# Conditioned block: two feed-forward layers around attention and a state-space mixer

A Trainium2 kernel in raw Bass, and a series of changes to it. Each change is traced through the code, then its result is given.

The kernel runs one block on one core, with a separate instruction stream per engine and explicit semaphores between them. The sync queue streams weight units through the three-slot `raw` ring; ScalarE and VectorE split each into a high and a low part, and the tensor engine multiplies three of the four products into PSUM banks. Alongside, nine modulation chunks are accumulated by `ada_unit` on VectorE (two shares of the second stay apart in `ada_parts`), summed over partitions by `ada_sum` on the tensor engine and stored in `mod` by `ada_take`, counted by `ada_ready`, `ada_summed` and `mod_ready`. The tensor engine also forms the means for the norms, the attention scores and values and the state-space products. Buffers such as `work`, `scratch` and the PSUM banks are reused from phase to phase, so every reuse rests on a semaphore count or on the order of one engine's queue.

## The inputs

The reference program's inputs, by name, type and shape:

~~~text
x: float32 [1, 256, 1024]
c: float32 [1, 1024]
w_ada: float32 [1, 1024, 9216]
b_ada: float32 [1, 9216]
ffn1_norm_pre: float32 [1, 1024]
ffn1_w_in: float32 [1, 1024, 5632]
ffn1_w_out: float32 [1, 2816, 1024]
ffn1_norm_post: float32 [1, 1024]
mix_norm_pre: float32 [1, 1024]
w_in_mix: float32 [1, 1024, 11296]
rel_bias: float32 [32, 8]
conv_w: float32 [1, 4, 4096]
conv_b: float32 [1, 4096]
dt_bias: float32 [1, 32]
a_log: float32 [1, 32]
d_skip: float32 [1, 32]
ssm_norm_w: float32 [1, 2048]
proj_a: float32 [1, 1024, 1024]
proj_b: float32 [1, 2048, 1024]
w_out_mix: float32 [1, 1024, 1024]
mix_norm_post: float32 [1, 1024]
ffn2_norm_pre: float32 [1, 1024]
ffn2_w_in: float32 [1, 1024, 5632]
ffn2_w_out: float32 [1, 2816, 1024]
ffn2_norm_post: float32 [1, 1024]
~~~

## The kernel

This version passes the check below. Parts that the changes do not touch are left out, as marked.

~~~python
from contextlib import ExitStack
import numpy as np
import concourse.bass as bass
from concourse import mybir
ALU = mybir.AluOpType
ACT = mybir.ActivationFunctionType
F32 = mybir.dt.float32
F32R = mybir.dt.float32r
AX_X = mybir.AxisListType.X
P = 128
T = 256
D = 1024
KT = D // P
H = 8
HID = 2816
INNER = 2048
SH = 32
G = 8
HG = SH // G
HP = INNER // SH
TAPS = 4
BUCKETS = 32
EPS = 1e-6
NEG = -1e30
MODS = 9
COL_Q, COL_K, COL_V = 0, D, 2 * D
COL_Z = 3 * D
COL_X = COL_Z + INNER
COL_B = COL_X + INNER
COL_C = COL_B + G * P
COL_DT = COL_C + G * P
COL_GA = COL_DT + SH
COL_GB = COL_GA + D
SH1, SC1, G1, SHM, SCM, GM, SH2, SC2, G2 = range(MODS)
PAIRS = HID // (2 * P)
RAW = 3
GR = 2 * RAW
U_F1IN = 0
U_F1OUT = U_F1IN + 2 * PAIRS
U_QKV = U_F1OUT + PAIRS
U_SSD = U_QKV + 12
U_GA = U_SSD + 3 * G
U_PA = U_GA + 4
U_PB = U_PA + 4
U_GB = U_PB + 8
U_WO = U_GB + 4
U_F2IN = U_WO + 4
U_F2OUT = U_F2IN + 2 * PAIRS
UNITS = U_F2OUT + PAIRS
def build(nc, x, c, w_ada, b_ada, norms, ffn_in, ffn_out, w_in_mix, rel_bias, conv_w, conv_b,
          dt_bias, a_log, d_skip, ssm_norm_w, proj_a, proj_b, w_out_mix,
          k_ident, k_flip, k_mask, k_onehot, k_causal, bias_rows, out):
    with ExitStack() as ctx:
        def sb(name, shape, dt=F32):
            return ctx.enter_context(nc.sbuf_tensor(name, shape, dt))
        def sem(name):
            return ctx.enter_context(nc.semaphore(name))
        ps = ctx.enter_context(nc.psum_tensor("ps", [P, 8, 512], F32))
# ... lines 59 to 62 left out
        u_low = sb("u_low", [P, KT, T], F32R)
        in_high = sb("in_high", [P, 24, T], F32R)
        in_low = sb("in_low", [P, 24, T], F32R)
        hT = sb("hT", [P, KT, T])
        work = sb("work", [P, KT, T])
        ada_ring = sb("ada_ring", [P, 2, 2048])
        ada_acc = sb("ada_acc", [P, D])
        ada_acc1 = raw[:, 2, 0:D]
        ada_parts = raw[:, 1].rearrange("p (j n) -> p j n", j=2)
        scratch = sb("scratch", [P, 5632])
        ident = sb("ident", [P, P])
        flip = sb("flip", [P, P])
        mask = sb("mask", [P, 384])
        ones = sb("ones", [P, P])
        ones_d = sb("ones_d", [P, P])
        ones_g = sb("ones_g", [P, P])
        par1 = sb("par1", [P, P])
        par2 = sb("par2", [P, TAPS, 32])
        par3 = sb("par3", [P, 48])
# ... lines 82 to 113 left out
        probsT = scratch[:, 4864:5632].rearrange("p (h k) -> p h k", h=2)
        conv = scratch[:, 0:1024].rearrange("p (c t) -> p c t", c=4)
        ssm_z = scratch[:, 1024:1536]
        yg = scratch[:, 1536:2048].rearrange("p (c t) -> p c t", c=2)
        decay = scratch[:, 2048:3584].rearrange("p (h t) -> p h t", h=HG)
        cbm = scratch[:, 3584:3968]
        xdt = scratch[:, 4096:4608].rearrange("p (s h d) -> p s h d", s=2, h=HG)
        gsq = scratch[:, 4608:5120].rearrange("p (c t) -> p c t", c=2)
        rms_g = scratch[:, 5120:5376]
        newton = scratch[:, 5376:5632]
        out_tok = scratch[:, 0:2048].rearrange("p (b s d) -> p b s d", b=4, s=2)
        ada_acc_sh2 = scratch[:, 0:1024]
        ada_acc_g2 = scratch[:, 1024:2048]
        gate_b = scratch[:, 0:1024].rearrange("p (r n) -> p r n", r=2)
        raw_loaded = [sem(f"raw_loaded{i}") for i in range(RAW)]
        high_ready, low_ready, used = sem("high_ready"), sem("low_ready"), sem("used")
        const_loaded, par_loaded, x_loaded = sem("const_loaded"), sem("par_loaded"), sem("x_loaded")
        c_loaded, c_turned, part_done = sem("c_loaded"), sem("c_turned"), sem("part_done")
        small_loaded, ones_set = sem("small_loaded"), sem("ones_set")
        onehot_loaded, bias_made, bias_copied, bias_stored, hankel_loaded, toep_turned, toep_ready = (
            sem("onehot_loaded"), sem("bias_made"), sem("bias_copied"), sem("bias_stored"),
# ... lines 135 to 171 left out
        GA_BANK = (0, 1, 5, 6)
        block = ctx.enter_context(nc.Block())
        def granule(n, g):
            return (2 * n + g) % GR
        def split_count(n, g, i, step):
            return 2 * n + g + 1 + 2 * step * i
        @block.sync
        def _(sp):
            def load(n, parts, i=0, step=0):
                if n >= RAW:
                    sp.wait_ge(low_ready, 2 * (n - RAW) + 2 + 2 * step * i)
                for dst, src in parts:
                    sp.dma_start(dst, src).then_inc(raw_loaded[n % RAW], 16)
            def halves(n):
                return [raw[:, n % RAW, g * 1024:(g + 1) * 1024] for g in range(2)]
            def col_unit(n, w, at, i=0, step=0):
                load(n, [(dst.rearrange("p (k n) -> p k n", k=4),
                          w[512 * g:512 * g + 512, bass.ds(at, 256)].rearrange("(k p) n -> p k n", p=P))
                         for g, dst in enumerate(halves(n))], i, step)
            def row_unit(n, w, at, i=0, step=0):
                load(n, [(dst, w[bass.ds(at + P * g, P), :]) for g, dst in enumerate(halves(n))], i, step)
            with nc.allow_non_contiguous_dma(reason="small"):
                sp.dma_start(ident[:], k_ident).then_inc(const_loaded, 16)
                sp.dma_start(par[0:8, 0, :], c.rearrange("a (r n) -> (a r) n", n=P)).then_inc(c_loaded, 16)
                sp.dma_start(work[:].rearrange("p k t -> p (k t)").rearrange("p (s d) -> p s d", s=2),
                             x[0].rearrange("(s p) d -> p s d", p=P)).then_inc(x_loaded, 16)
                sp.dma_start(par[8:80, 0, :], b_ada.rearrange("a (r n) -> (a r) n", n=P)).then_inc(par_loaded, 16)
                for m, g in enumerate(norms):
                    sp.dma_start(par[80 + 8 * m:88 + 8 * m, 0, :],
# ... lines 201 to 216 left out
            def ffn(f, u_in, u_out):
                w_in, w_out = ffn_in[f], ffn_out[f]
                def pair(p, i=0):
                    col_unit(u_in + 2 * p, w_in, 256 * p + 768 * i, i, 6)
                    if f == 0 and p == 0:
                        small_loads()
                        sp.wait_ge(parts_summed, 1)
                    col_unit(u_in + 2 * p + 1, w_in, HID + 256 * p + 768 * i, i, 6)
                pair(0)
                if f == 0:
                    sp.wait_ge(ada_summed, 2)
                pair(1)
                with sp.Fori(0, (PAIRS - 2) // 3) as i:
                    for p in range(2, 5):
                        pair(p, i)
                with sp.Fori(0, PAIRS // 3) as i:
                    for u in range(3):
                        row_unit(u_out + u, w_out, 256 * u + 768 * i, i, 3)
                for u in range(PAIRS // 3 * 3, PAIRS):
                    row_unit(u_out + u, w_out, 256 * u)
# ... lines 237 to 260 left out
                sp.wait_ge(out_copied, b + 1)
                sp.dma_start(out[0, :, 256 * b:256 * b + 256].rearrange("(s p) d -> p s d", p=P),
                             out_tok[:, b]).then_inc(stored, 16)
            sp.wait_ge(stored, 4 * 16)
        @block.gpsimd
        def _(pool):
            pool.memset(eps[:], EPS).then_inc(ones_set, 1)
            pool.memset(ones[:], 1.0).then_inc(ones_set, 1)
            pool.memset(ones_d[:], 1.0 / D).then_inc(ones_set, 1)
            pool.memset(ones_g[:], 1.0 / (HG * HP)).then_inc(ones_set, 1)
            def ada_src(chunk, k2):
                return w_ada[0][k2 * 256:(k2 + 1) * 256, bass.ds(chunk * D, D)].rearrange("(k p) n -> p k n", p=P)
            for j in range(8):
                if j >= 4:
                    pool.wait_ge(ada_used, j - 3)
                dst = ada_ring[:, j % 4, :] if j % 4 < 2 else scratch[:, (j % 4 - 2) * 2048:(j % 4 - 1) * 2048]
                pool.dma_start(dst.rearrange("p (k n) -> p k n", k=2), ada_src((SC1, SH1)[j // 4], j % 4)).then_inc(
                    ada_loaded[j % 4], 16)
            def ada_load(ch, j):
                pool.wait_ge(ada_used, 4 * ch + j - 1)
                pool.dma_start(ada_ring[:, j % 2, :].rearrange("p (k n) -> p k n", k=2),
                               ada_src(ch, j)).then_inc(ada_loaded[j % 2], 16)
            def add_part(f):
                for b in range(2):
                    pool.wait_ge(term_ready, KT * f + 2 * b + 2)
                    pool.tensor_tensor(hT[:, 2 * b:2 * b + 2, :], hT[:, 2 * b:2 * b + 2, :],
                                       work[:, 2 * b:2 * b + 2, :], ALU.add).then_inc(h_early, 1)
                if f == 2:
                    return
                m = 2 * f + 2
                for b in range(2):
                    pool.wait_ge(squared, 4 * m + b + 1)
                    pool.tensor_tensor(work[:, 2 * b, :], work[:, 2 * b, :], work[:, 2 * b + 1, :],
                                       ALU.add).then_inc(pair_early, 1)
                pool.wait_ge(pair_early, 2 * m)
                pool.tensor_tensor(work[:, 0, :], work[:, 0, :], work[:, 2, :], ALU.add).then_inc(quad_early, 1)
            with pool.Fori(G1, SC2) as ch:
                for j in range(4):
# ... lines 299 to 303 left out
            ada_load(SC2, 3)
            pool.wait_ge(const_loaded, 16)
            pool.wait_ge(dt_done, 1)
            pool.tensor_copy(sel, ident[0:SH, 0:HG].unsqueeze(2).to_broadcast([SH, HG, P])).then_inc(sel_ready, 1)
            def y_gate(g):
                pool.wait_ge(y_skip, g + 1)
                pool.wait_ge(z_silu, g + 1)
                pool.tensor_tensor(yg, yg, ssm_z.rearrange("p (c t) -> p c t", c=2), ALU.mult).then_inc(y_gated, 1)
            def g_sum(g):
                pool.wait_ge(g_squared, g + 1)
                pool.tensor_tensor(gsq[:, 0, :], gsq[:, 0, :], gsq[:, 1, :], ALU.add).then_inc(g_summed, 1)
            def g_low(g):
                pool.wait_ge(g_hi, g + 1)
                pool.tensor_tensor(in_low[:, bass.ds(8 + 2 * g, 2), :], gsq,
                                   in_high[:, bass.ds(8 + 2 * g, 2), :].bitcast(F32), ALU.subtract).then_inc(g_lo, 1)
            def ssm(g):
                pool.wait_ge(ssd_cum, g)
                pool.tensor_copy(sel, ident[0:SH, bass.ds(HG * g, HG)].unsqueeze(2).to_broadcast([SH, HG, P])
                                 ).then_inc(sel_ready, 1)
# ... lines 323 to 339 left out
        def _(act):
            def split(n, i=0, step=0, halves=(0, 1)):
                if n >= UNITS:
                    return
                act.wait_ge(raw_loaded[n % RAW], 32 * (n // RAW + 1) + 32 * (step // RAW) * i)
                for g in halves:
                    if 2 * n + g >= GR:
                        act.wait_ge(used, split_count(n, g, i, step) - GR)
                    nc.scalar.activation(w_high[:, granule(n, g), :], raw[:, n % RAW, g * 1024:(g + 1) * 1024],
                                         ACT.Copy).then_inc(high_ready, 1)
            act.dma_start(rel_tab[:], rel_bias).then_inc(onehot_loaded, 16)
            act.dma_start(onehot, k_onehot).then_inc(onehot_loaded, 16)
            act.dma_start(causal, k_causal).then_inc(onehot_loaded, 16)
            act.wait_ge(c_turned, 1)
            nc.scalar.activation(cs[:], ps[:, 4, 0:KT], ACT.Silu).then_inc(cs_ready, 1)
# ... lines 355 to 368 left out
            def shift(f):
                if f == 0:
                    act.wait_ge(mod_ready, 2)
                for k in range(KT):
                    act.wait_ge(scaled, KT * f + k + 1)
                    nc.scalar.activation(u_high[:, k, :], work[:, k, :], ACT.Identity,
                                         bias=mod[:, 3 * f, k:k + 1]).then_inc(u_hi, 1)
            def after_part(f, bank, last=False):
                for b in range(4):
                    if b < 3:
                        act.wait_ge(part_done, 3 * f + b + 1)
                    else:
                        act.wait_ge(used, 2 * (U_QKV, U_F2IN, UNITS)[f])
                    nc.scalar.activation(work[:, 2 * b:2 * b + 2, :],
                                         ps[:, bank + b, :].rearrange("p (k t) -> p k t", k=2),
# ... lines 384 to 393 left out
            def ffn(f, u_in, u_out):
                def pair(p, i=0):
# ... lines 396 to 399 left out
                    if f == 0 and p == 0:
                        act.wait_ge(par_turned, 3)
                    nc.scalar.activation(silu_a[:, p % 3, :], ps[:, 2 * (p % 3), :], ACT.Silu).then_inc(silu_done, 1)
                    act.wait_ge(s_done, PAIRS * f + p + 1 + 3 * i)
# ... lines 404 to 432 left out
                nc.scalar.activation(dts[:, 3], dts[:, 2], ACT.Ln, bias=1.0).then_inc(dt_act, 1)
            def turn_copy(i):
                act.wait_ge(probs_turned, i + 1)
                nc.scalar.activation(probsT, ps[:, 5:7, 0:384], ACT.Copy).then_inc(probsT_ready, 1)
            def o_split(i):
                act.wait_ge(pv_done, i + 1)
                nc.scalar.activation(in_high[:, bass.ds(2 * i, 2), :],
                                     ps[:, 7, :].rearrange("p (h q) -> p h q", h=2), ACT.Copy).then_inc(o_hi, 1)
            def attention(i, first):
                n, r = U_QKV, (0 if first else i)
                split(n + 3, r, 3)
                act.wait_ge(used, 2 * n + 2 + 6 * r)
                nc.scalar.activation(qT, ps[:, 0, :].rearrange("p (h q) -> p h q", h=2), ACT.Copy,
                                     scale=float(P) ** -0.5).then_inc(q_copied, 1)
                if first:
                    dt_chain()
                split(n + 4, r, 3)
                if not first:
                    turn_copy(i - 1)
                split(n + 5, r, 3)
                act.wait_ge(used, 2 * n + 6 + 6 * r)
                nc.scalar.activation(vT, ps[:, 2, :].rearrange("p (h q) -> p h q", h=2),
                                     ACT.Copy).then_inc(v_copied, 1)
                if first:
                    act.wait_ge(cum_turned, 1)
                    nc.scalar.activation(cum_high[:], ps[0:SH, 6, 0:T], ACT.Copy).then_inc(cum_hi, 1)
                else:
                    o_split(i - 1)
                act.wait_ge(max_ready, i + 1)
                for j in range(4):
                    part = probs[:, j % 2, 0:256] if j < 2 else probs[:, j % 2, 256:384]
                    ins = nc.scalar.activation(part, part, ACT.Exp, bias=nmax[:, j:j + 1],
                                               accum_out=rsum[:, j:j + 1])
                ins.then_inc(exp_done, 1)
# ... lines 467 to 537 left out
            act.wait_ge(bias_copied, 1)
            act.dma_start(bias_rows, causal).then_inc(bias_stored, 16)
            split(0)
            shift(0)
# ... lines 542 to 546 left out
            act.wait_ge(ada_used, 8)
            act.dma_start(hankel, bass.AP(bias_rows.tensor, 0, [[1, P], [384, H], [1, T]])).then_inc(hankel_loaded, 16)
            ffn(0, U_F1IN, U_F1OUT)
            after_part(0, 4)
# ... lines 551 to 593 left out
            shift(2)
            ffn(1, U_F2IN, U_F2OUT)
            after_part(2, 4, last=True)
            for b in range(4):
                act.wait_ge(out_turned, b + 1)
                nc.scalar.activation(out_tok[:, b], ps[:, b, :].rearrange("p (s d) -> p s d", s=2),
                                     ACT.Copy).then_inc(out_copied, 1)
        @block.vector
        def _(dve):
            done = [0]
            def after(ins):
                done[0] += 1
                ins.then_inc(own, 1)
                dve.wait_ge(own, done[0])
            def split(n, i=0, step=0, halves=(0, 1)):
                if n >= UNITS:
                    return
                for g in halves:
                    dve.wait_ge(high_ready, split_count(n, g, i, step))
                    dve.tensor_tensor(w_low[:, granule(n, g), :], raw[:, n % RAW, g * 1024:(g + 1) * 1024],
                                      w_high[:, granule(n, g), :].bitcast(F32), ALU.subtract).then_inc(low_ready, 1)
            def ada_unit(ch, j, i=0):
                acc = {1: ada_acc1, SH2: ada_acc_sh2, G2: ada_acc_g2}.get(ch, ada_acc[:])
                if ch < 2:
                    slot, count = j, 16 * (ch + 1)
                else:
                    slot = j % 2
                    count = 16 * (2 + 2 * (ch - 2) + j // 2 + 1) + 32 * i
                src = ada_ring[:, slot, :] if slot < 2 else scratch[:, (slot - 2) * 2048:(slot - 1) * 2048]
                dve.wait_ge(ada_loaded[slot], count)
                if j == 0 and ch >= 2 and ch not in (SH2, G2):
                    dve.wait_ge(ada_summed, ch + i)
                step = 8 * ch + 2 * j + 8 * i
                if ch == 1:
                    step -= min(j, 2)
                elif ch > 1:
                    step -= 2
                for k in range(1 if ch == 1 and j < 2 else 2):
                    part, col = src[:, k * D:(k + 1) * D], cs[:, 2 * j + k:2 * j + k + 1]
                    if j == 0 and k == 0:
                        ins = dve.tensor_scalar(acc, part, col, None, ALU.mult)
                    else:
                        dve.wait_ge(ada_step, step)
                        ins = dve.scalar_tensor_tensor(out=acc, in0=part, scalar=col, in1=acc,
                                                       op0=ALU.mult, op1=ALU.add)
                    ins.then_inc(ada_step, 1)
                    step = step + 1
                dve.wait_ge(ada_step, step)
                if ch == 1 and j < 2:
                    dve.wait_ge(ada_scaled, j + 1)
                dve.sem_inc(ada_used, 1)
                if j == 3:
                    dve.sem_inc(ada_ready, 1)
            def ada_take(ch, bank, i=0, nth=None):
                dve.wait_ge(ada_summed, (ch if nth is None else nth) + 1 + i)
                dve.tensor_tensor(mod[:, bass.ds(ch + i, 1), :].rearrange("p a k -> p (a k)"), ps[:, bank, 0:KT],
                                  par1[:, bass.ds(KT + KT * ch + KT * i, KT)], ALU.add).then_inc(mod_ready, 1)
            def gain(m):
                return par1[:, 80 + 8 * m:88 + 8 * m]
            def make_scale_in(f):
                dve.wait_ge(mod_ready, 3 * f + 2 if f else 1)
                after(dve.scalar_tensor_tensor(out=scale_in[:, f, :], in0=mod[:, 3 * f + 1, :], scalar=1.0,
                                               in1=gain(2 * f), op0=ALU.add, op1=ALU.mult))
            def make_scale_out(f):
                dve.wait_ge(mod_ready, 3 * f + 3)
                after(dve.scalar_tensor_tensor(out=scale_out[:, f, :], in0=mod[:, 3 * f + 2, :],
                                               scalar=1.0 if f == 1 else 0.5, in1=gain(2 * f + 1),
                                               op0=ALU.mult, op1=ALU.mult))
            def add_squares(m):
                for q, pair, quad in ((0, pair_early, quad_early), (1, pair_late, quad_late)):
                    if q == 0 and m % 2 == 0:
                        continue
                    for b in (2 * q, 2 * q + 1):
                        dve.wait_ge(squared, 4 * m + b + 1)
                        dve.tensor_tensor(work[:, 2 * b, :], work[:, 2 * b, :], work[:, 2 * b + 1, :],
                                          ALU.add).then_inc(pair, 1)
                    dve.wait_ge(pair, 2 * m)
                    dve.tensor_tensor(work[:, 4 * q, :], work[:, 4 * q, :], work[:, 4 * q + 2, :],
                                      ALU.add).then_inc(quad, 1)
# ... lines 673 to 676 left out
            def in_norm(f):
                if f:
                    add_squares(2 * f)
                    make_rms(2 * f)
                def low(k):
                    dve.wait_ge(u_hi, KT * f + k + 1)
                    dve.scalar_tensor_tensor(out=u_low[:, k, :], in0=work[:, k, :], scalar=mod[:, 3 * f, k:k + 1],
                                             in1=u_high[:, k, :].bitcast(F32), op0=ALU.add,
                                             op1=ALU.subtract).then_inc(u_lo, 1)
                for k in range(KT):
                    dve.scalar_tensor_tensor(out=work[:, k, :], in0=hT[:, k, :], scalar=scale_in[:, f, k:k + 1],
                                             in1=rms[:], op0=ALU.mult, op1=ALU.mult).then_inc(scaled, 1)
                    if f and k >= 2:
                        low(k - 2)
                if f:
                    low(KT - 2)
                    low(KT - 1)
                    return
                split(0, halves=(0,))
                ada_take(SH1, 7, nth=1)
                for k in range(KT):
                    low(k)
                    if k == 3:
                        split(0, halves=(1,))
            def scale_part(f, bank):
                if f == 2:
                    add_squares(5)
                make_rms(2 * f + 1)
                for k in range(KT):
                    dve.scalar_tensor_tensor(out=work[:, k, :],
                                             in0=ps[:, bank + k // 2, T * (k % 2):T * (k % 2) + T],
                                             scalar=scale_out[:, f, k:k + 1], in1=rms[:], op0=ALU.mult,
                                             op1=ALU.mult).then_inc(term_ready, 1)
                    if k in (5, 7):
                        dve.wait_ge(term_ready, KT * f + k + 1)
                        dve.tensor_tensor(hT[:, k - 1:k + 1, :], hT[:, k - 1:k + 1, :], work[:, k - 1:k + 1, :],
                                          ALU.add).then_inc(h_late, 1)
            def ffn(f, u_in, u_out):
# ... lines 715 to 746 left out
                if f == 1:
# ... lines 748 to 751 left out
                    for u in range(end, PAIRS):
                        split(u_out + u + 3)
                    return
                ada_after = {2: [(SH2, 0)], 3: [(SH2, 1)], 4: [(SH2, 2)], 5: [(SH2, 3)]}
                for u in range(PAIRS - 1):
                    split(u_out + u + 3)
                    if u == 2:
                        make_scale_out(0)
                        make_scale_in(1)
                    for ch, j in ada_after.get(u, ()):
                        ada_unit(ch, j)
                add_squares(1)
            def turn_copy(i):
                dve.wait_ge(probs_turned, i + 1)
                dve.tensor_copy(v_tok, ps[:, 7, :].rearrange("p (h s d) -> p h s d", h=2, s=2)).then_inc(v_ready, 1)
            def o_split(i):
                dve.wait_ge(o_hi, i + 1)
                dve.tensor_tensor(in_low[:, bass.ds(2 * i, 2), :], ps[:, 7, :].rearrange("p (h q) -> p h q", h=2),
                                  in_high[:, bass.ds(2 * i, 2), :].bitcast(F32), ALU.subtract).then_inc(o_lo, 1)
            def dt_chain():
# ... lines 772 to 778 left out
                dve.scalar_tensor_tensor(out=dts[:, 2], in0=dt[:], scalar=-1.0,
                                         in1=aexp[:].unsqueeze(1).to_broadcast([P, 2, SH]), op0=ALU.mult,
                                         op1=ALU.mult).then_inc(dt_ready, 1)
            def attention(i, first):
                n, r = U_QKV, (0 if first else i)
                split(n + 3, r, 3)
                if first:
                    dt_chain()
                    ada_unit(SC2, 0)
                split(n + 4, r, 3)
                dve.wait_ge(used, 2 * n + 4 + 6 * r)
                dve.tensor_copy(kTt, ps[:, 1, :].rearrange("p (h q) -> p h q", h=2)).then_inc(k_copied, 1)
                if not first:
                    turn_copy(i - 1)
                if first:
                    ada_unit(SC2, 1)
                split(n + 5, r, 3)
                if first:
                    dve.wait_ge(cum_done, 1)
                    dve.tensor_copy(cum[:], ps[:, 5, 2 * SH:4 * SH].rearrange("p (s h) -> p s h", s=2)
                                    ).then_inc(cum_copied, 1)
                    dve.wait_ge(toep_ready, 4)
                dve.wait_ge(scores_done, i + 1)
                dve.tensor_tensor(probs[:, :, 0:256], ps[:, 3:5, 0:256], toep[:, bass.ds(2 * i, 2), :],
                                  ALU.add).then_inc(softmax_step, 1)
                dve.tensor_tensor(probs[:, :, 256:384], ps[:, 3:5, 256:384], toep[:, bass.ds(2 * i, 2), 128:256],
                                  ALU.add).then_inc(softmax_step, 1)
                dve.wait_ge(softmax_step, 7 * i + 2)
                dve.tensor_reduce(rsum[:, 0:2], probs[:, :, 0:256], AX_X, ALU.max).then_inc(softmax_step, 1)
                dve.tensor_reduce(rsum[:, 2:4], probs[:, :, 256:384], AX_X, ALU.max).then_inc(softmax_step, 1)
                dve.wait_ge(softmax_step, 7 * i + 4)
                dve.tensor_scalar(nmax[:], rsum[:], -1.0, None, ALU.mult).then_inc(max_ready, 1)
                if first:
                    dve.wait_ge(cum_hi, 1)
                    dve.tensor_tensor(cum_low[:], ps[0:SH, 6, 0:T], cum_high[:].bitcast(F32),
                                      ALU.subtract).then_inc(cum_lo, 1)
                else:
                    o_split(i - 1)
                dve.wait_ge(exp_done, i + 1)
                dve.reciprocal(rsum[:], rsum[:]).then_inc(softmax_step, 1)
                dve.wait_ge(softmax_step, 7 * i + 5)
                dve.tensor_tensor(probs[:, :, 0:256], probs[:, :, 0:256],
                                  rsum[:, 0:2].unsqueeze(2).to_broadcast([P, 2, 256]),
                                  ALU.mult).then_inc(softmax_step, 1)
                dve.tensor_tensor(probs[:, :, 256:384], probs[:, :, 256:384],
                                  rsum[:, 2:4].unsqueeze(2).to_broadcast([P, 2, 128]),
                                  ALU.mult).then_inc(softmax_step, 1)
                dve.wait_ge(softmax_step, 7 * i + 7)
                dve.sem_inc(probs_ready, 1)
                if first:
                    ada_unit(SC2, 2)
                    ada_unit(SC2, 3)
# ... lines 831 to 901 left out
            for j in range(4):
                ada_unit(0, j)
            dve.wait_ge(par_turned, 1)
            dve.tensor_copy(par1[:], ps[:, 4, 0:P]).then_inc(par_copied, 1)
            ada_unit(1, 0)
# ... lines 907 to 916 left out
            split(1)
            dve.wait_ge(par_turned, 3)
            dve.tensor_copy(par2[:].rearrange("p t r -> p (t r)"), ps[:, 4, P:2 * P]).then_inc(par_copied, 1)
            dve.tensor_copy(par3[:], ps[:, 4, 2 * P:2 * P + 48]).then_inc(par_copied, 1)
            split(2)
            dve.wait_ge(dtw_hi, 1)
            dve.tensor_tensor(dtw_low, dtw[:], dtw_high.bitcast(F32), ALU.subtract).then_inc(dtw_lo, 1)
            ffn(0, U_F1IN, U_F1OUT)
            scale_part(0, 4)
            in_norm(1)
            split(U_QKV + 2)
            ada_take(GM, 2)
            ada_take(SH2, 3)
            make_scale_out(1)
            attention(0, True)
            with dve.Fori(1, H // 2) as i:
                attention(i, False)
            ssm(0)
            ssm(1)
            with dve.Fori(2, G) as g:
                ssm(g)
            g_norm(G - 2)
# ... lines 939 to 983 left out
        def _(pe):
            def three(out, k_high, k_low, x_high, x_low, start, stop):
                pe.matmul(out, k_high, x_high, start=start, stop=False, skip_group_check=True)
                pe.matmul(out, k_high, x_low, start=False, stop=False, skip_group_check=True)
                return pe.matmul(out, k_low, x_high, start=False, stop=stop, skip_group_check=True)
            def col_unit(n, bank, i=0, step=0, fresh=None):
                for g in range(2):
                    pe.wait_ge(low_ready, split_count(n, g, i, step))
                    wh = w_high[:, granule(n, g), :].rearrange("p (k n) -> p k n", k=4)
                    wl = w_low[:, granule(n, g), :].rearrange("p (k n) -> p k n", k=4)
# ... lines 994 to 1001 left out
                    ins.then_inc(used, 1)
            def row_unit(n, bank, kt, first, last, i=0, step=0, completes=False):
                for g in range(2):
                    pe.wait_ge(low_ready, split_count(n, g, i, step))
                    for m in range(8):
                        at = slice(P * m, P * m + P)
# ... lines 1008 to 1015 left out
            def mean(m, bank):
                for q in range(2):
                    pe.wait_ge((quad_early, quad_late)[q], m)
                    ins = pe.matmul(ps[:, bank, 0:T], ones_d[:], work[:, 4 * q, :], start=(q == 0), stop=(q == 1),
                                    skip_group_check=True)
                ins.then_inc(mean_done, 1)
            def ada_sum(ch, bank, i=0):
                acc = {1: ada_acc1, SH2: ada_acc_sh2, G2: ada_acc_g2}.get(ch, ada_acc[:])
                if ch == 1:
                    for j in range(2):
                        pe.wait_ge(ada_scaled, j + 1)
                        for k in range(KT):
                            ins = pe.matmul(ps[:, bank, k:k + 1], ada_parts[:, j, P * k:P * k + P], ones[:, 0:1],
                                            start=(j == 0 and k == 0), stop=False, skip_group_check=True)
                    ins.then_inc(parts_summed, 1)
                pe.wait_ge(ada_ready, ch + 1 + i)
                for k in range(KT):
                    ins = pe.matmul(ps[:, bank, k:k + 1], acc[:, P * k:P * k + P], ones[:, 0:1],
                                    start=(ch != 1), stop=True, skip_group_check=True)
                ins.then_inc(ada_summed, 1)
            def ffn(f, u_in, u_out):
                def pair(p, i=0):
                    if p >= 2:
                        pe.wait_ge(s_done, PAIRS * f + p - 1 + 3 * i)
                    col_unit(u_in + 2 * p, 2 * (p % 3), i, 6, KT * (0, 2)[f] if p == 0 else None)
                    if f == 0 and p == 0:
                        pe.wait_ge(small_loaded, 10 * 16)
                        pe.transpose(ps[:, 4, P:2 * P], par[:, 1, :], ident[:]).then_inc(par_turned, 1)
                        pe.transpose(ps[:, 4, 2 * P:2 * P + 48], par[0:48, 2, :],
                                     ident[0:48, 0:48]).then_inc(par_turned, 1)
                    if f == 0 and p == 3:
                        ada_sum(G1, 7, i)
                    col_unit(u_in + 2 * p + 1, 2 * (p % 3) + 1, i, 6)
                def out_unit(u, i=0):
                    pe.wait_ge(s_lo, PAIRS * f + u + 1 + 3 * i)
                    row_unit(u_out + u, 4, 2 * u + 6 * i, u == 0, u == PAIRS - 1, i, 3,
                             completes=(u == PAIRS - 1))
                pair(0)
                pair(1)
# ... lines 1055 to 1061 left out
                if f == 0:
                    pe.wait_ge(mod_ready, GM)
                else:
                    pe.wait_ge(mod_ready, MODS)
                out_unit(0)
                out_unit(1)
                pe.wait_ge(s_done, PAIRS * f + PAIRS)
                with pe.Fori(0, (PAIRS - 4) // 3) as i:
                    for u in range(2, 5):
                        out_unit(u, i)
                for u in range((PAIRS - 4) // 3 * 3 + 2, PAIRS - 1):
                    out_unit(u)
                out_unit(PAIRS - 1)
            def scores(i):
                pe.wait_ge(q_copied, i + 1)
                pe.wait_ge(k_copied, i + 1)
                for h in range(2):
                    pe.matmul(ps[:, 3 + h, 0:256], qT[:, h, 128:256], kTt[:, h, :], start=True, stop=True)
                    ins = pe.matmul(ps[:, 3 + h, 256:384], qT[:, h, 0:128], kTt[:, h, 0:128], start=True, stop=True)
                ins.then_inc(scores_done, 1)
# ... lines 1082 to 1092 left out
            def values(i):
# ... lines 1094 to 1100 left out
                ins.then_inc(pv_done, 1)
            def attention(i, first):
                n, r = U_QKV, (0 if first else i)
                if not first:
                    pe.wait_ge(q_copied, i)
                col_unit(n, 0, r, 3, KT if first else None)
                if first:
                    pe.wait_ge(dtw_lo, 1)
                    pe.wait_ge(toep_ready, 4)
                    for s in range(2):
                        for k in range(KT):
                            at = slice(s * P, s * P + P)
                            dst = ps[:, 5, SH * s:SH * s + SH]
                            pe.matmul(dst, u_high[:, k, at], dtw_high[:, k, :], start=(k == 0), stop=False,
                                      skip_group_check=True)
                            pe.matmul(dst, u_high[:, k, at], dtw_low[:, k, :], start=False, stop=False,
                                      skip_group_check=True)
                            ins = pe.matmul(dst, u_low[:, k, at], dtw_high[:, k, :], start=False, stop=(k == KT - 1),
                                            skip_group_check=True)
                    ins.then_inc(dt_done, 1)
                else:
                    pe.wait_ge(k_copied, i)
                col_unit(n + 1, 1, r, 3)
                if first:
                    pe.wait_ge(mod_ready, SH2 + 1)
                else:
                    turn(i - 1)
                    pe.wait_ge(v_copied, i)
                col_unit(n + 2, 2, r, 3)
                if first:
                    pe.wait_ge(dt_ready, 1)
                    da = dts[:, 2]
                    pe.matmul(ps[:, 5, 2 * SH:3 * SH], mask[:, 0:P], da[:, 0, :], start=True, stop=True)
                    pe.matmul(ps[:, 5, 3 * SH:4 * SH], ones[:], da[:, 0, :], start=True, stop=False,
                              skip_group_check=True)
                    pe.matmul(ps[:, 5, 3 * SH:4 * SH], mask[:, 0:P], da[:, 1, :], start=False, stop=True,
                              skip_group_check=True).then_inc(cum_done, 1)
                scores(i)
                if first:
                    pe.wait_ge(cum_copied, 1)
                    pe.transpose(ps[0:SH, 6, 0:P], cum[:, 0, :], ident[:])
                    pe.transpose(ps[0:SH, 6, P:2 * P], cum[:, 1, :], ident[:]).then_inc(cum_turned, 1)
                else:
                    values(i - 1)
            def stage_in(g):
                pe.wait_ge(conv_silu, 2 * g + 2)
                for s in range(2):
                    for q in range(2):
                        at = 256 * s + P * q
                        pe.transpose(ps[:, 4, at:at + P], conv[:, q, s * P:s * P + P], ident[:])
                pe.matmul(ps[:, 3, 0:T], conv[:, 2, 0:P], conv[:, 3, :], start=True, stop=True)
                pe.matmul(ps[:, 3, T:T + P], conv[:, 2, P:T], conv[:, 3, P:T], start=True,
                          stop=True).then_inc(ssd_in, 1)
                if isinstance(g, int) and g == 0:
                    pe.wait_ge(cum_lo, 1)
                pe.wait_ge(sel_ready, g + 1)
                for j in range(HG):
                    dst = ps[:, 5 + j // 2, T * (j % 2):T * (j % 2) + T]
                    pe.matmul(dst, sel[:, j, :], cum_high[:], start=True, stop=False, skip_group_check=True)
                    ins = pe.matmul(dst, sel[:, j, :], cum_low[:], start=False, stop=True, skip_group_check=True)
                ins.then_inc(ssd_cum, 1)
            def stage_y(g):
                pe.wait_ge(w_ready, g + 1)
                pe.wait_ge(xdt_ready, g + 1)
# ... lines 1165 to 1171 left out
            def stage_mean(g):
                pe.wait_ge(g_summed, g + 1)
                pe.wait_ge(y_skip, g + 1)
                pe.matmul(ps[:, 7, 0:T], ones_g[:], gsq[:, 0, :], start=True, stop=True).then_inc(g_mean, 1)
            def ssm(g):
                count = g if isinstance(g, int) else 2
# ... lines 1178 to 1210 left out
            pe.wait_ge(c_loaded, 16)
            pe.transpose(ps[:, 4, 0:KT], par[0:KT, 0, :], ident[0:KT, 0:KT]).then_inc(c_turned, 1)
            pe.wait_ge(x_loaded, 16)
            x_tok = work[:].rearrange("p k t -> p (k t)").rearrange("p (s d) -> p s d", s=2)
            for k in range(KT):
# ... lines 1216 to 1218 left out
                if k % 2 == 1:
                    ins.then_inc(x_turned, 1)
            pe.wait_ge(ones_set, 4)
            for k in range(KT):
                pe.wait_ge(squared, k // 2 + 1)
# ... lines 1224 to 1227 left out
            pe.wait_ge(par_loaded, 7 * 16)
            pe.wait_ge(cs_ready, 1)
            pe.transpose(ps[:, 4, 0:P], par[:, 0, :], ident[:]).then_inc(par_turned, 1)
            ada_sum(0, 7)
            pe.wait_ge(mod_ready, 1)
            ada_sum(1, 7)
            ffn(0, U_F1IN, U_F1OUT)
            mean(1, 0)
            ada_sum(GM, 2)
            ada_sum(SH2, 3)
            mean(2, 1)
            pe.wait_ge(hankel_loaded, 16)
            for b in range(4):
                ins = pe.matmul(ps[:, 4 + b, :], flip[:], hankel[:, 2 * b:2 * b + 2, :], start=True, stop=True)
            ins.then_inc(toep_turned, 1)
            attention(0, True)
            with pe.Fori(1, H // 2) as i:
                attention(i, False)
            ssm(0)
            ssm(1)
# ... lines 1248 to 1298 left out
_INS = ['x', 'c', 'w_ada', 'b_ada', 'ffn1_norm_pre', 'ffn1_w_in', 'ffn1_w_out', 'ffn1_norm_post', 'mix_norm_pre',
# ... lines 1300 to 1316 left out
def kernel(**inputs):
# ... lines 1318 to 1322 left out
    a = {name: nc.dram_tensor(f"in_{name}", v.shape, mybir.dt.from_np(v.dtype), kind="ExternalInput").ap()
         for name, v in arrays.items()}
    out = nc.dram_tensor("out_0", (1, T, D), F32, kind="ExternalOutput").ap()
    bias_rows = nc.dram_tensor("bias_rows", (H, 384), F32, kind="Internal").ap()
    build(nc, a['x'], a['c'], a['w_ada'], a['b_ada'],
          [a[n] for n in ('ffn1_norm_pre', 'ffn1_norm_post', 'mix_norm_pre', 'mix_norm_post', 'ffn2_norm_pre',
                          'ffn2_norm_post')],
          [a['ffn1_w_in'][0], a['ffn2_w_in'][0]], [a['ffn1_w_out'][0], a['ffn2_w_out'][0]], a['w_in_mix'],
          a['rel_bias'], a['conv_w'], a['conv_b'], a['dt_bias'], a['a_log'], a['d_skip'], a['ssm_norm_w'],
          a['proj_a'], a['proj_b'], a['w_out_mix'], a['k_ident'], a['k_flip'], a['k_mask'], a['k_onehot'],
          a['k_causal'], bias_rows, out)
    r = run_bass_kernel_spmd(nc, [{f"in_{n}": v for n, v in arrays.items()}], core_ids=[0])
    return r.results[0]["out_0"]
~~~

## The check

Each version is built for the chip and then run in the instruction-level simulator with its race detector on. The run must end, and the outputs must be finite and agree with the reference within bounds. A version can fail by a data race (a PSUM bank conflict among them), a semaphore race, a deadlock, NaN or inf, wrong values, a read of memory that it has not written, or a refusal by the build. The simulator fills memory that was never written with NaN and refuses most reads of bytes that still belong to an earlier tile.

## Change 1, to the kernel above

~~~diff
--- before.py
+++ after.py
@@ -1234,7 +1234,7 @@
             ffn(0, U_F1IN, U_F1OUT)
             mean(1, 0)
             ada_sum(GM, 2)
-            ada_sum(SH2, 3)
+            pe.wait_ge(mod_ready, GM + 1)
             mean(2, 1)
             pe.wait_ge(hankel_loaded, 16)
             for b in range(4):
@@ -1329,7 +1329,7 @@
                           'ffn2_norm_post')],
           [a['ffn1_w_in'][0], a['ffn2_w_in'][0]], [a['ffn1_w_out'][0], a['ffn2_w_out'][0]], a['w_in_mix'],
           a['rel_bias'], a['conv_w'], a['conv_b'], a['dt_bias'], a['a_log'], a['d_skip'], a['ssm_norm_w'],
-          a['proj_a'], a['proj_b'], a['w_out_mix'], a['k_ident'], a['k_flip'], a['k_mask'], a['k_onehot'],
-          a['k_causal'], bias_rows, out)
+          a['proj_a'], a['proj_b'], a['w_out_mix'], a['k_ident'], a['k_flip'], a['k_mask'], a['k_onehot'], a['k_causal'],
+          bias_rows, out)
     r = run_bass_kernel_spmd(nc, [{f"in_{n}": v for n, v in arrays.items()}], core_ids=[0])
     return r.results[0]["out_0"]
~~~

The tensor engine no longer runs `ada_sum(SH2, 3)` after `ada_sum(GM, 2)`; it waits there for `mod_ready` to reach `GM + 1`, and an argument list is re-wrapped. Two things are to be checked: whether `ada_summed` still reaches the count that `ada_take(SH2, 3)` waits for, and whether `mod_ready` can reach `GM + 1` without the vector engine first needing `mean(2, 1)`.

`ada_summed` rises by one per `ada_sum`. Chunks 0 to 4 are summed within or before `ffn(0, U_F1IN, U_F1OUT)`, giving 5, and `ada_sum(GM, 2)` makes 6. `ada_take(SH2, 3)` waits for `ch + 1`, which is 7. The next sum would be that of `SC2`, whose `ada_unit` calls stand in `attention(0, True)`, behind that take. The count stays at 6, so that wait cannot pass, but the vector engine must first reach it.

`mod_ready` is raised by `ada_take`. Five takes leave it at 5, and `GM + 1` is 6. The sixth is `ada_take(GM, 2)`, which stands after `in_norm(1)` in the vector program. `in_norm(1)` runs `add_squares(2)` and `make_rms(2)`, then multiplies by `rms[:]`; the mean of those squares is the tensor engine's `mean(2, 1)`.

That mean now stands behind `pe.wait_ge(mod_ready, GM + 1)`. The tensor engine waits for the sixth take, the take stands behind the norm, and the norm needs the mean behind the tensor engine's wait. The circle closes before the `SH2` count is ever tested.

Verdict: it deadlocks.

Result: the version deadlocked.

~~~text
DeadlockException: Deadlock detected!
simulate(): machine quiescent with 29 timeline(s) still parked — deadlock:
  core 0 I-1027: parked on SemWait { wait: SyncWait { sync_type: semaphore, id: 138, ant_name: Some("mean_done"), wait_mode: sem_ge_imm, wait_value: Some(3), wait_reg: None }, receive_overhead_ns: 8 }
  core 0 I-1029: parked on DeviceAcquire { device: Engine { engine: Activation, component: WAIT_STAGE }, role: OTHER, parts: DeviceParts { mask: 65535, mode: 0 } }
  core 0 I-1031: parked on DeviceAcquire { device: Engine { engine: Activation, component: WAIT_STAGE }, role: OTHER, parts: DeviceParts { mask: 65535, mode: 0 } }
  core 0 I-1033: parked on DeviceAcquire { device: Engine { engine: Activation, component: WAIT_STAGE }, role: OTHER, parts: DeviceParts { mask: 65535, mode: 0 } }
[cut]
~~~

## Change 2, to the kernel above

~~~diff
--- before.py
+++ after.py
@@ -655,7 +655,7 @@
                 after(dve.scalar_tensor_tensor(out=scale_in[:, f, :], in0=mod[:, 3 * f + 1, :], scalar=1.0,
                                                in1=gain(2 * f), op0=ALU.add, op1=ALU.mult))
             def make_scale_out(f):
-                dve.wait_ge(mod_ready, 3 * f + 3)
+                dve.wait_ge(mod_ready, (3, 7, 9)[f])
                 after(dve.scalar_tensor_tensor(out=scale_out[:, f, :], in0=mod[:, 3 * f + 2, :],
                                                scalar=1.0 if f == 1 else 0.5, in1=gain(2 * f + 1),
                                                op0=ALU.mult, op1=ALU.mult))
@@ -758,6 +758,8 @@
                     if u == 2:
                         make_scale_out(0)
                         make_scale_in(1)
+                    if u == 8:
+                        ada_take(SH2, 1, nth=GM)
                     for ch, j in ada_after.get(u, ()):
                         ada_unit(ch, j)
                 add_squares(1)
~~~

The vector engine gains an `ada_take(SH2, 1, nth=GM)` at `u == 8` of the first `ffn`, and `make_scale_out` takes its `mod_ready` thresholds from the tuple `(3, 7, 9)`. Two things are to be checked: whether bank 1 holds the `SH2` sums when that `ada_take` reads it, and whether `ada_summed` can reach `GM + 1` while the vector engine is still inside `ffn(0, U_F1IN, U_F1OUT)`.

In the first `ffn`, `pair(p)` sends its second projection to bank `2 * (p % 3) + 1`, so pairs 0, 3, 6 and 9 write bank 1. The only `SH2` sum is `ada_sum(SH2, 3)`, which writes bank 3 after the whole `ffn`. Bank 1 would therefore give the take projection values, a fault of its own. `ada_take` waits before it reads, so the wait is met first.

With `nth=GM` that wait is for `ada_summed` at 6. Chunks 0 to 4 give 5, and the sixth increment is `ada_sum(GM, 2)`, which the tensor engine issues after `mean(1, 0)`. `mean(1, 0)` waits for `quad_early` and `quad_late` at 1. For `m` = 1 both come from the vector engine's `add_squares(1)`; the pool's `add_part(0)` needs `term_ready` from `scale_part(0, 4)`, which is later still.

`add_squares(1)` follows the `u` loop, and `u == 8` is inside it. The vector engine waits for the sixth sum, the sum stands behind the mean, and the mean waits for squares that the vector engine has yet to add. Nothing moves again.

Verdict: it deadlocks.

Result: the version deadlocked.

~~~text
DeadlockException: Deadlock detected!
simulate(): machine quiescent with 69 timeline(s) still parked — deadlock:
  core 0 I-1017: parked on SemWait { wait: SyncWait { sync_type: semaphore, id: 138, ant_name: Some("mean_done"), wait_mode: sem_ge_imm, wait_value: Some(2), wait_reg: None }, receive_overhead_ns: 8 }
  core 0 I-1019: parked on DeviceAcquire { device: Engine { engine: Activation, component: WAIT_STAGE }, role: OTHER, parts: DeviceParts { mask: 65535, mode: 0 } }
  core 0 I-1021: parked on DeviceAcquire { device: Engine { engine: Activation, component: WAIT_STAGE }, role: OTHER, parts: DeviceParts { mask: 65535, mode: 0 } }
  core 0 I-1023: parked on DeviceAcquire { device: Engine { engine: Activation, component: WAIT_STAGE }, role: OTHER, parts: DeviceParts { mask: 65535, mode: 0 } }
[cut]
~~~

## Change 3, to the kernel above

~~~diff
--- before.py
+++ after.py
@@ -69,6 +69,7 @@
         ada_acc = sb("ada_acc", [P, D])
         ada_acc1 = raw[:, 2, 0:D]
         ada_parts = raw[:, 1].rearrange("p (j n) -> p j n", j=2)
+        ada_acc_sh2 = work[:, 0:4, :].rearrange("p k t -> p (k t)")
         scratch = sb("scratch", [P, 5632])
         ident = sb("ident", [P, P])
         flip = sb("flip", [P, P])
@@ -122,7 +123,6 @@
         rms_g = scratch[:, 5120:5376]
         newton = scratch[:, 5376:5632]
         out_tok = scratch[:, 0:2048].rearrange("p (b s d) -> p b s d", b=4, s=2)
-        ada_acc_sh2 = scratch[:, 0:1024]
         ada_acc_g2 = scratch[:, 1024:2048]
         gate_b = scratch[:, 0:1024].rearrange("p (r n) -> p r n", r=2)
         raw_loaded = [sem(f"raw_loaded{i}") for i in range(RAW)]
@@ -267,7 +267,7 @@
             pool.memset(eps[:], EPS).then_inc(ones_set, 1)
             pool.memset(ones[:], 1.0).then_inc(ones_set, 1)
             pool.memset(ones_d[:], 1.0 / D).then_inc(ones_set, 1)
-            pool.memset(ones_g[:], 1.0 / (HG * HP)).then_inc(ones_set, 1)
+            pool.memset(ones_g[:], HG ** -1 * HP ** -1).then_inc(ones_set, 1)
             def ada_src(chunk, k2):
                 return w_ada[0][k2 * 256:(k2 + 1) * 256, bass.ds(chunk * D, D)].rearrange("(k p) n -> p k n", p=P)
             for j in range(8):
@@ -439,7 +439,10 @@
                 nc.scalar.activation(in_high[:, bass.ds(2 * i, 2), :],
                                      ps[:, 7, :].rearrange("p (h q) -> p h q", h=2), ACT.Copy).then_inc(o_hi, 1)
             def attention(i, first):
-                n, r = U_QKV, (0 if first else i)
+                if first:
+                    n, r = U_QKV, 0
+                else:
+                    n, r = U_QKV, i
                 split(n + 3, r, 3)
                 act.wait_ge(used, 2 * n + 2 + 6 * r)
                 nc.scalar.activation(qT, ps[:, 0, :].rearrange("p (h q) -> p h q", h=2), ACT.Copy,
@@ -600,11 +603,11 @@
                                      ACT.Copy).then_inc(out_copied, 1)
         @block.vector
         def _(dve):
-            done = [0]
+            step = [0]
             def after(ins):
-                done[0] += 1
+                step[0] += 1
                 ins.then_inc(own, 1)
-                dve.wait_ge(own, done[0])
+                dve.wait_ge(own, step[0])
             def split(n, i=0, step=0, halves=(0, 1)):
                 if n >= UNITS:
                     return
@@ -655,7 +658,7 @@
                 after(dve.scalar_tensor_tensor(out=scale_in[:, f, :], in0=mod[:, 3 * f + 1, :], scalar=1.0,
                                                in1=gain(2 * f), op0=ALU.add, op1=ALU.mult))
             def make_scale_out(f):
-                dve.wait_ge(mod_ready, 3 * f + 3)
+                dve.wait_ge(mod_ready, (3, 7, 9)[f])
                 after(dve.scalar_tensor_tensor(out=scale_out[:, f, :], in0=mod[:, 3 * f + 2, :],
                                                scalar=1.0 if f == 1 else 0.5, in1=gain(2 * f + 1),
                                                op0=ALU.mult, op1=ALU.mult))
@@ -758,6 +761,8 @@
                     if u == 2:
                         make_scale_out(0)
                         make_scale_in(1)
+                    if u == 8:
+                        ada_take(SH2, 1, nth=GM)
                     for ch, j in ada_after.get(u, ()):
                         ada_unit(ch, j)
                 add_squares(1)
@@ -925,8 +930,7 @@
             scale_part(0, 4)
             in_norm(1)
             split(U_QKV + 2)
-            ada_take(GM, 2)
-            ada_take(SH2, 3)
+            ada_take(GM, 2, nth=SH2)
             make_scale_out(1)
             attention(0, True)
             with dve.Fori(1, H // 2) as i:
@@ -1041,8 +1045,7 @@
                     if f == 0 and p == 0:
                         pe.wait_ge(small_loaded, 10 * 16)
                         pe.transpose(ps[:, 4, P:2 * P], par[:, 1, :], ident[:]).then_inc(par_turned, 1)
-                        pe.transpose(ps[:, 4, 2 * P:2 * P + 48], par[0:48, 2, :],
-                                     ident[0:48, 0:48]).then_inc(par_turned, 1)
+                        pe.transpose(ps[:, 4, 2 * P:2 * P + 48], par[0:48, 2, :], ident[0:48, 0:48]).then_inc(par_turned, 1)
                     if f == 0 and p == 3:
                         ada_sum(G1, 7, i)
                     col_unit(u_in + 2 * p + 1, 2 * (p % 3) + 1, i, 6)
@@ -1069,6 +1072,8 @@
                 with pe.Fori(0, (PAIRS - 4) // 3) as i:
                     for u in range(2, 5):
                         out_unit(u, i)
+                if f == 0:
+                    ada_sum(SH2, 1)
                 for u in range((PAIRS - 4) // 3 * 3 + 2, PAIRS - 1):
                     out_unit(u)
                 out_unit(PAIRS - 1)
@@ -1151,8 +1156,6 @@
                 pe.matmul(ps[:, 3, 0:T], conv[:, 2, 0:P], conv[:, 3, :], start=True, stop=True)
                 pe.matmul(ps[:, 3, T:T + P], conv[:, 2, P:T], conv[:, 3, P:T], start=True,
                           stop=True).then_inc(ssd_in, 1)
-                if isinstance(g, int) and g == 0:
-                    pe.wait_ge(cum_lo, 1)
                 pe.wait_ge(sel_ready, g + 1)
                 for j in range(HG):
                     dst = ps[:, 5 + j // 2, T * (j % 2):T * (j % 2) + T]
@@ -1234,7 +1237,7 @@
             ffn(0, U_F1IN, U_F1OUT)
             mean(1, 0)
             ada_sum(GM, 2)
-            ada_sum(SH2, 3)
+            pe.wait_ge(mod_ready, GM + 1)
             mean(2, 1)
             pe.wait_ge(hankel_loaded, 16)
             for b in range(4):
@@ -1329,7 +1332,7 @@
                           'ffn2_norm_post')],
           [a['ffn1_w_in'][0], a['ffn2_w_in'][0]], [a['ffn1_w_out'][0], a['ffn2_w_out'][0]], a['w_in_mix'],
           a['rel_bias'], a['conv_w'], a['conv_b'], a['dt_bias'], a['a_log'], a['d_skip'], a['ssm_norm_w'],
-          a['proj_a'], a['proj_b'], a['w_out_mix'], a['k_ident'], a['k_flip'], a['k_mask'], a['k_onehot'],
-          a['k_causal'], bias_rows, out)
+          a['proj_a'], a['proj_b'], a['w_out_mix'], a['k_ident'], a['k_flip'], a['k_mask'], a['k_onehot'], a['k_causal'],
+          bias_rows, out)
     r = run_bass_kernel_spmd(nc, [{f"in_{n}": v for n, v in arrays.items()}], core_ids=[0])
     return r.results[0]["out_0"]
~~~

The `SH2` accumulator moves to `work`, its sum and take move into the first `ffn` on bank 1 with renumbered waits, `stage_in` drops its `cum_lo` wait, and some expressions are rewritten. Two things are to be checked: whether `work[:, 0:4, :]` stays untouched by others from `ada_unit(SH2, 0)` until `ada_sum(SH2, 1)` has read it, and whether `cum_low` is complete before `stage_in(0)` reads it.

`ada_unit(SH2, 0)` to `ada_unit(SH2, 3)` run at `u` = 2 to 5. By then every `low(k)` of `in_norm(0)` has waited for `u_hi`, so ScalarE's reads of `work` are over. The next writer, `after_part(0, 4)`, waits for `part_done`, which belongs to the unit with `completes=(u == PAIRS - 1)`. `ada_sum(SH2, 1)` stands before that unit, and matmuls complete in program order (the Trainium skill, "PSUM — Partial Sum Buffer"). The accumulator is safe.

The `SH2` sum is now the sixth and `GM` the seventh, as `nth=GM` and `nth=SH2` await; `mod_ready` goes to 6, then 7, as `(3, 7, 9)` awaits. `s_done` at 11 frees bank 1, and `pe.wait_ge(mod_ready, GM + 1)` holds `mean(2, 1)` off it until the take has read. The sum needs the vector engine only up to `u` = 5.

`cum_low` is written in `attention(0, True)`. Before `ssm(0)`, `scores(1)` waits for `k_copied` at 2, given by a copy in `attention(1, False)`, several instructions later in VectorE's strict FIFO. `cum_low` is complete by then.

Verdict: it passes the check.

Result: the version passed the check.
